# A change to a kernel

A Trainium2 kernel in Tile. Each change is traced through the code before it is run; then its result is given, and at the end why.

## The inputs

From the reference program:

~~~python
D_MODEL = 1024
BATCH = 1
SEQ = 256
DEPTH = 2
HEAD_DIM = 64
ATTN_Q_HEADS = 8
ATTN_KV_HEADS = 2
ATTN_GROUP = ATTN_Q_HEADS // ATTN_KV_HEADS
ATTN_WIDTH = ATTN_Q_HEADS * HEAD_DIM
ATTN_KV_WIDTH = ATTN_KV_HEADS * HEAD_DIM
WINDOW = 128
ATTN_BLOCK = 128
RWKV_HEADS = 8
RWKV_WIDTH = RWKV_HEADS * HEAD_DIM
DECAY_LORA = 64
ICLR_LORA = 64
GATE_LORA = 128
RWKV_SIZES = (RWKV_WIDTH, RWKV_WIDTH, RWKV_WIDTH, DECAY_LORA, ICLR_LORA, GATE_LORA)
RWKV_COLS = sum(RWKV_SIZES)
RWKV_LN_EPS = 64e-5
RET_HEADS = 8
RET_WIDTH = RET_HEADS * HEAD_DIM
RET_CHUNK = 128
ROPE_BASE = 10000.0
N_BRANCH = 3
IN_SIZES = (ATTN_WIDTH, ATTN_KV_WIDTH, ATTN_KV_WIDTH, RWKV_COLS,
            RET_WIDTH, RET_WIDTH, RET_WIDTH, RET_WIDTH, N_BRANCH * D_MODEL)
IN_WIDTH = sum(IN_SIZES)
D_FF = -((-8 * D_MODEL) // (3 * 256)) * 256
NORM_EPS = 1e-6
kernel_name = 'hybrid_swa_rwkv7_retention_block'
_drawn_inputs = setup_inputs
def setup_inputs(seed: int = 0) -> dict:
    key = jax.random.key(seed)
    ks = jax.random.split(key, 25)
    L = DEPTH
    def nrm(k, shape, scale):
        return jax.random.normal(k, shape, jnp.float32) * scale
    return {
        'x': nrm(ks[0], (BATCH, SEQ, D_MODEL), 1.0),
        'norm1_g': 1.0 + nrm(ks[1], (L, D_MODEL), 0.02),
        'w_in': nrm(ks[2], (L, D_MODEL, IN_WIDTH), D_MODEL ** -0.5),
        'attn_q_norm_g': 1.0 + nrm(ks[3], (L, HEAD_DIM), 0.02),
        'attn_k_norm_g': 1.0 + nrm(ks[4], (L, HEAD_DIM), 0.02),
        'attn_sinks': nrm(ks[5], (L, ATTN_Q_HEADS), 0.5),
        'w_attn_o': nrm(ks[6], (L, ATTN_WIDTH, D_MODEL), ATTN_WIDTH ** -0.5),
        'rwkv_shift_mu': jax.random.uniform(ks[7], (L, RWKV_COLS), jnp.float32),
        'rwkv_w0': jax.random.uniform(ks[8], (L, RWKV_WIDTH), jnp.float32, minval=-6.0, maxval=1.0),
        'rwkv_w2': nrm(ks[9], (L, DECAY_LORA, RWKV_WIDTH), 0.1 * DECAY_LORA ** -0.5),
        'rwkv_a0': nrm(ks[10], (L, RWKV_WIDTH), 0.1),
        'rwkv_a2': nrm(ks[11], (L, ICLR_LORA, RWKV_WIDTH), ICLR_LORA ** -0.5),
        'rwkv_g2': nrm(ks[12], (L, GATE_LORA, RWKV_WIDTH), GATE_LORA ** -0.5),
        'rwkv_k_k': 0.85 + nrm(ks[13], (L, RWKV_WIDTH), 0.02),
        'rwkv_k_a': 1.0 + nrm(ks[14], (L, RWKV_WIDTH), 0.02),
        'rwkv_r_k': nrm(ks[15], (L, RWKV_HEADS, HEAD_DIM), 0.1),
        'rwkv_lnx_g': 1.0 + nrm(ks[16], (L, RWKV_WIDTH), 0.02),
        'rwkv_lnx_b': nrm(ks[17], (L, RWKV_WIDTH), 0.02),
        'w_rwkv_o': nrm(ks[18], (L, RWKV_WIDTH, D_MODEL), RWKV_WIDTH ** -0.5),
        'w_ret_o': nrm(ks[19], (L, RET_WIDTH, D_MODEL), RET_WIDTH ** -0.5),
        'w_out': nrm(ks[20], (L, D_MODEL, D_MODEL), D_MODEL ** -0.5),
        'norm2_g': 1.0 + nrm(ks[21], (L, D_MODEL), 0.02),
        'w_ffn_gate': nrm(ks[22], (L, D_MODEL, D_FF), D_MODEL ** -0.5),
        'w_ffn_up': nrm(ks[23], (L, D_MODEL, D_FF), D_MODEL ** -0.5),
        'w_ffn_down': nrm(ks[24], (L, D_FF, D_MODEL), D_FF ** -0.5),
    }
def setup_inputs(seed=0):
    import zlib
    import numpy as np
    out = dict(_drawn_inputs(seed))
    spreads = {}
    factors = {'attn_q_norm_g': 8.0,
     'attn_k_norm_g': 8.0,
     'attn_sinks': 4.004,
     'rwkv_w2': 8.0,
     'rwkv_a0': 3.261,
     'rwkv_k_k': 8.0,
     'rwkv_k_a': 5.838,
     'rwkv_lnx_g': 6.147,
     'rwkv_lnx_b': 6.112}
    for name, (base, spread) in spreads.items():
        noise = np.random.default_rng([zlib.crc32(name.encode()), seed]).standard_normal(out[name].shape)
        drawn = base * np.exp(spread * noise) if base else spread * noise
        out[name] = jnp.asarray(drawn.astype(out[name].dtype))
    for name, factor in factors.items():
        out[name] = (out[name] * factor).astype(out[name].dtype)
    return out
~~~

## The kernel

This version passes the check below. Parts that the changes do not touch are left out, as marked.

~~~python
import heapq
import math
from contextlib import ExitStack, contextmanager
import numpy as np
import concourse.bass as bass
import concourse.tile as tile
from concourse import mybir
from concourse._compat import with_exitstack
F32 = mybir.dt.float32
F32R = mybir.dt.float32r
AF = mybir.ActivationFunctionType
ALU = mybir.AluOpType
AX = mybir.AxisListType
PSUM = bass.MemoryType.PSUM
L = 2
T = 256
D = 1024
H = 8
DFF = 2816
DECAY_C = -0.5 * float(np.exp(-0.5))
NEG = -1e30
NRAW, NWH, NWL, NR, NM, NS, NK = 3, 3, 3, 14, 5, 4, 5
AHEAD = 1
LAT_SAME, LAT_X, LAT_IN, LAT_SIDE, LAT_OUT, LAT_DMA, LAT_ISSUE = 130, 150, 250, 400, 200, 930, 1290
TAU, UCOLD, UWARM, UMIN = 2000, 0.45, 0.75, 0.6
_CONST = {}
# ... lines 27 to 29 left out
    cols = {}
# ... lines 31 to 69 left out
_INS = ["x", "norm1_g", "w_in", "attn_q_norm_g", "attn_k_norm_g", "attn_sinks", "w_attn_o",
# ... lines 71 to 74 left out
    def __init__(self, prog, name, eng):
        self._p, self._n, self._e = prog, name, eng
    def __getattr__(self, method):
        fn = getattr(self._e, method)
        def call(*args, **kw):
            self._p.add(self._n, method, fn, args, kw)
        return call
def _is_ap(a):
    return hasattr(a, "tensor") and hasattr(a, "ap")
class _Pool:
    def __init__(self, name, bufs, pool):
        self.name, self.bufs, self.pool = name, bufs, pool
class Program:
    def __init__(self, nc):
        self.nc, self.ops, self.acc, self.tiles, self.tags, self.bulk = nc, [], {}, {}, {}, False
        self.stream, self.split, self.urgent, self.unit, self.after = 0, False, False, 0, None
        self.bundle = None
    def engine(self, name, eng):
        return _Engine(self, name, eng)
    def tile(self, pool, *a, **k):
        bufs = k.get("bufs", pool.bufs)
        ap = pool.pool.tile(*a, **k)
        key = (pool.name, k.get("tag") or k["name"])
        q = self.stream if self.stream == 1 or pool.name in ("s", "sm", "pss") else 0
        self.tags.setdefault(key, [bufs, {}])[1].setdefault(q, []).append(ap.tensor.name)
        self.tiles[ap.tensor.name] = (key, q)
        return ap
    @contextmanager
    def together(self, share=1.0):
        self.bundle = [None, share]
        yield
        self.bundle = None
    def latest(self, stream):
        return max((i for i, o in enumerate(self.ops) if o["stream"] == stream and not o["bulk"] and o["eng"] == "DVE"), default=None)
    @staticmethod
    def region(ap):
        t = ap.tensor
        row = 1
        for n in t.shape[1:]:
            row *= n
        p0, f0 = divmod(ap.offset, row)
        ext = 0
        for st, n in list(ap.ap)[1:]:
            ext += abs(st) * (n - 1)
        return p0, p0 + list(ap.ap)[0][1], f0, f0 + ext + 1
    def cost(self, eng, method, args, kw, out, ins):
        n = 1
        for _, c in list(out.ap)[1:]:
# ... lines 123 to 130 left out
        src = any(_psum(a) for a in ins)
# ... lines 132 to 154 left out
    def dense(eng, method, args, kw):
        if eng != "PE":
            return 0.0
        a = args[1] if method == "transpose" else kw["lhsT"]
        return a.ap[0][1] / 128.0
# ... lines 160 to 168 left out
        def edge(j, kind):
            if j != i:
                preds[j] = max(preds.get(j, 0), kind)
# ... lines 172 to 203 left out
        self.ops.append(dict(eng=eng, calls=[(fn, args, kw)], preds=preds, touch=set(touched),
                             cost=cost, method=method, bulk=self.bulk and eng == "PE",
                             stream=self.stream, split=self.split, unit=self.unit, dense=self.dense(eng, method, args, kw),
                             urgent=self.urgent or (eng != "PE" and any(self.tiles[t][0][0] == "psg" for t in touched))))
    @staticmethod
    def lat(a, b, bulk=False):
        if a == b:
            return 0 if a in ("PE", "DMA") else LAT_SAME
        if b == "DMA":
            return LAT_ISSUE
        if a == "DMA":
            return LAT_DMA
        if a == "PE":
            return LAT_OUT
        if b == "PE":
            return LAT_IN if bulk else LAT_SIDE
        return LAT_X
# ... lines 221 to 257 left out
        def key(i):
            o = ops[i]
            if o["bulk"]:
                return (3 if util < UMIN else 1, bl[i])
            if o["urgent"]:
                return (4, bl[i])
            if o["split"]:
                if o["eng"] == "DMA":
                    return (3, -o["unit"])
                return (3 if o["unit"] <= cur + AHEAD else 1, -o["unit"])
            return (2, bl[i])
        def push(i):
            heapq.heappush(wait[ops[i]["eng"]], (est[i], i))
# ... lines 271 to 363 left out
    def emit(self, tc):
        order = self.order = self.schedule()
        with tc.manual_schedule():
            for i in order:
                for fn, args, kw in self.ops[i]["calls"]:
                    fn(*args, **kw)
def _psum(a):
    return a.space == PSUM
@with_exitstack
def hybrid_kernel(ctx: ExitStack, tc: tile.TileContext, A: dict, cst_d: bass.AP, out: bass.AP, layers=L):
    nc = tc.nc
    rec = Program(nc)
    TL = rec.tile
    V, S, P, G = rec.engine("DVE", nc.vector), rec.engine("ACT", nc.scalar), rec.engine("PE", nc.tensor), rec.engine("POOL", nc.gpsimd)
    dma = rec.engine("DMA", nc.sync).dma_start
    _, off = _constants()
    NC = cst_d.shape[1]
    pool = lambda name, bufs, **k: _Pool(name, bufs, ctx.enter_context(tc.tile_pool(name=name, bufs=bufs, **k)))
    cp = pool("const", 1)
# ... lines 383 to 397 left out
    RT = lambda shape, name: TL(r_p, shape, F32, tag="r", name=name)
    MT = lambda shape, name: TL(m_p, shape, F32, tag="m", name=name)
    ST = lambda shape, name: TL(s_p, shape, F32, tag="s", name=name)
    KT = lambda shape, name: TL(k_p, shape, F32, tag="k", name=name)
    PG = lambda shape, name: TL(ps_g, shape, F32, tag="g", name=name)
    PS = lambda shape, name: TL(ps_s, shape, F32, tag="s", name=name)
    def bc(ap, shape):
        return ap.to_broadcast(shape)
    def tt(out, a, b, op):
        V.tensor_tensor(out=out, in0=a, in1=b, op=op)
    def stt(out, a, sc, b, op0, op1):
        V.scalar_tensor_tensor(out=out, in0=a, scalar=sc, in1=b, op0=op0, op1=op1)
    def ts(out, a, s1, s2, op0, op1=None):
        if op1 is None:
            V.tensor_scalar(out=out, in0=a, scalar1=s1, scalar2=None, op0=op0)
        else:
            V.tensor_scalar(out=out, in0=a, scalar1=s1, scalar2=s2, op0=op0, op1=op1)
    def act(out, a, f, scale=1.0, bias=0.0, **k):
        S.activation(out=out, in_=a, func=f, scale=scale, bias=bias, **k)
    def mm(out, lhsT, rhs, start=True, stop=True):
        P.matmul(out, lhsT=lhsT, rhs=rhs, start=start, stop=stop)
    HR = (slice(0, 64), slice(64, 128))
    MUL, ADD, SUB, MAX = ALU.mult, ALU.add, ALU.subtract, ALU.max
    x_t = [TL(cp, [128, D], F32, name=f"x{i}") for i in range(2)]
    cst = TL(cp, [128, NC], F32, name="cst")
    def C(name):
        o, n = off[name]
        return cst[:, o:o + n]
    def load_g(src, l):
        g = MT([128, D], "gbc")
        for cb in range(2):
            rec.after = rec.latest(0)
            dma(out=g[:, cb * 512:(cb + 1) * 512], in_=bcast_rows(src, 512, l * D + cb * 512))
        rec.after = None
        return g
    def bcast_rows(src, n, o):
        return bass.AP(tensor=src.tensor, offset=src.offset + o, ap=[[0, 128], [1, n]])
    gbc = MT([128, D], "gbc")
    ni = off["ident"][1]
    for cb in range(2):
        rec.urgent, rec.split, rec.unit = cb == 0, cb == 1, 1.5
        c_ = slice(cb * 512, (cb + 1) * 512)
        dma(out=x_t[0][:, c_], in_=A["x"][0, 0:128, c_])
        dma(out=gbc[:, c_], in_=bcast_rows(A["norm1_g"], 512, cb * 512))
        if cb == 0:
            dma(out=cst[:, :ni], in_=cst_d[:, :ni])
        dma(out=x_t[1][:, c_], in_=A["x"][0, 128:256, c_])
    rec.split = False
    ident = C("ident")
    wcount = [-1]
    def wunit(src, nk, n):
        wcount[0] += 1
        s_, rec.split, rec.stream, rec.unit = rec.stream, True, 0, wcount[0]
        raw = TL(raw_p, [128, nk, n], F32, tag="raw", name="raw", bufs=NRAW)
        dma(out=raw, in_=src.rearrange("(k p) n -> p k n", p=128))
        wh = TL(wh_p, [128, nk, n], F32R, tag="wh", name="wh", bufs=NWH)
        S.copy(wh, raw)
        wl = TL(wl_p, [128, nk, n], F32R, tag="wl", name="wl", bufs=NWL)
        tt(wl, raw, wh.bitcast(F32), SUB)
        rec.split, rec.stream = False, s_
        return wh, wl
    def mm3(ps, xh, xl, wh, wl, first, last):
        mm(ps, xh, wh, first, False)
        mm(ps, xh, wl, False, False)
        mm(ps, xl, wh, False, last)
    def gemm_tok(w, lhs, nkt, n, ps, kt0=0, tot=None, tts=(0, 1)):
        tot = nkt if tot is None else tot
        nk = 1024 // n
        for u in range(0, nkt, nk):
            c = min(nk, nkt - u)
            wh, wl = wunit(w[u * 128:(u + c) * 128, :], c, n)
            for t in tts:
                for k in range(c):
                    kt = kt0 + u + k
                    xh, xl = lhs(kt, t)
                    rec.bulk = True
                    mm3(ps[t][:, :n], xh, xl, wh[:, k, :], wl[:, k, :], kt == 0, kt == tot - 1)
                    rec.bulk = False
    def lhs_of(tiles):
        def f(kt, t):
            h, lo = tiles[kt // 4]
            return (h[:, kt % 4, t * 128:(t + 1) * 128], lo[:, kt % 4, t * 128:(t + 1) * 128])
        return f
    def transposes(dst, src, n=4):
        for j in range(n):
            P.transpose(dst[:, j * 128:(j + 1) * 128], src[:, j * 128:(j + 1) * 128], ident)
    def split(pt, hi, lo):
        S.copy(hi, pt)
        tt(lo, pt, hi.bitcast(F32), SUB)
    def new_norm():
        st = {"ss": TL(sm_p, [128, 4], F32, tag="nss", name="nss"), "tiles": []}
        return st
    def norm_cb(st, cb):
        hi = TL(ht_p, [128, 4, T], F32R, tag="ht", name="hth")
        lo = TL(ht_p, [128, 4, T], F32R, tag="ht", name="htl")
        st["tiles"].append((hi, lo))
    def norm_part(st, g, t, cb):
        hi, lo = st["tiles"][cb]
        xs = x_t[t][:, cb * 512:(cb + 1) * 512]
        xg = ST([128, 512], "xg")
        tt(xg, xs, g[:, cb * 512:(cb + 1) * 512], MUL)
        pt = PS([128, 512], "ptn")
        transposes(pt, xg)
        split(pt.rearrange("p (k t) -> p k t", k=4),
              hi[:, :, t * 128:(t + 1) * 128], lo[:, :, t * 128:(t + 1) * 128])
        jk = ST([128, 512], "jk")
        act(jk, xs, AF.Square, accum_out=st["ss"][:, 2 * t + cb:2 * t + cb + 1])
    def norm_stats(st):
        sq = TL(sm_p, [128, 2], F32, tag="nsq", name="nsq")
        ss3 = st["ss"].rearrange("p (t c) -> p t c", t=2)
        tt(sq.rearrange("p (t o) -> p t o", o=1), ss3[:, :, 0:1], ss3[:, :, 1:2], ADD)
        ts(sq, sq, 1.0 / D, 1e-6, MUL, ADD)
        rs = TL(sm_p, [128, 2], F32, tag="nrs", name="nrs")
        G.tensor_tensor(out=rs, in0=sq, in1=C("mh")[:, :2], op=ALU.pow)
        hrs = TL(sm_p, [128, 2], F32, tag="nhrs", name="nhrs")
        ts(hrs, rs, 0.5, None, MUL)
        st["rs"], st["hrs"] = rs, hrs
    st = new_norm()
    for cb in range(2):
        norm_cb(st, cb)
        for i in range(2):
            norm_part(st, gbc, i, cb)
    dma(out=cst[:, ni:], in_=cst_d[:, ni:])
    norm_stats(st)
    vraw = ST([68, 128], "vraw")
    dma(out=vraw[0:28, :], in_=A["rwkv_shift_mu"].rearrange("l (c p) -> (l c) p", p=128))
    vo = {}
    for i, (nm, key) in enumerate([("w0", "rwkv_w0"), ("a0", "rwkv_a0"), ("kk", "rwkv_k_k"),
                                   ("ka", "rwkv_k_a"), ("rk", "rwkv_r_k")]):
        src = A[key]
        if nm == "rk":
            src = src.rearrange("l h n -> l (h n)")
        dma(out=vraw[28 + 8 * i:36 + 8 * i, :], in_=src.rearrange("l (c p) -> (l c) p", p=128))
        vo[nm] = 28 + 8 * i
    vec = TL(cp, [128, 68], F32, name="vec")
    pv = PS([128, 68], "pv")
    P.transpose(pv, vraw, ident[0:68, 0:68])
    S.copy(vec, pv)
    omu = TL(cp, [128, 28], F32, name="omu")
    ts(omu, vec[:, 0:28], -1.0, 1.0, MUL, ADD)
    hw = TL(cp, [128, 16], F32, name="hw")
    ts(hw, vec[:, 28:44], 0.5, None, MUL)
    nka = TL(cp, [128, 8], F32, name="nka")
    ts(nka, vec[:, vo["ka"]:vo["ka"] + 8], -1.0, None, MUL)
    oka = TL(cp, [128, 8], F32, name="oka")
    ts(oka, vec[:, vo["ka"]:vo["ka"] + 8], -1.0, 1.0, MUL, ADD)
    qng = TL(cp, [128, 2, 2, 64], F32, name="qng")
    snk = TL(cp, [128, 16], F32, name="snk")
    for l in range(L):
        dma(out=qng[:, l, 0, :], in_=bcast_rows(A["attn_q_norm_g"], 64, l * 64))
        dma(out=qng[:, l, 1, :], in_=bcast_rows(A["attn_k_norm_g"], 64, l * 64))
    dma(out=snk, in_=bcast_rows(A["attn_sinks"], 16, 0))
# ... lines 550 to 555 left out
    for l in range(layers):
        w_in = A["w_in"][l]
        hts = st["tiles"]
# ... lines 559 to 562 left out
        dma(out=wa2[0:64, :], in_=A["rwkv_w2"][l])
        dma(out=wa2[64:128, :], in_=A["rwkv_a2"][l])
        dma(out=g2, in_=A["rwkv_g2"][l])
        def proj_tok(c0, n, name):
            ps = [PG([128, n], name) for _ in range(2)]
            gemm_tok(w_in[:, c0:c0 + n], hT, 8, n, ps)
            return ps
# ... lines 570 to 582 left out
        def rope_T(ps, dstT, keep=None):
            for t in range(2):
                t1, t2 = rope(ps, t)
                if keep is not None and t == 0:
                    qr = keep
                else:
                    qr = ST([128, 512], "qr")
                tt(qr, t1, t2, ADD)
                pt = PS([128, 512], "ptr")
                transposes(pt, qr)
                S.copy(dstT[:, :, t * 128:(t + 1) * 128], pt.rearrange("p (k t) -> p k t", k=4))
        rec.stream = 2
# ... lines 595 to 597 left out
        rec.stream = 0
# ... lines 599 to 603 left out
        RB = TL(z_p, [128, T], F32, tag="RB", name="RB", bufs=1)
# ... lines 605 to 614 left out
        for u in (6, 2, 3, 0, 1, 4, 5):
# ... lines 616 to 637 left out
            if u == 6:
# ... lines 639 to 660 left out
                EI = TL(r_p, [128, 4, 4, 65], F32, tag="r", name="EI")
# ... lines 662 to 664 left out
                EN = RT([128, 4, T], "EN")
                act(EN, cum, AF.Exp, scale=-DECAY_C)
                PC = TL(sm_p, [128, 4, 4], F32, tag="PC", name="PC")
                S.copy(PC, EI[:, :, :, 64])
            rec.stream = 0
        ob = []
        def head_sums(src, name):
            ph = PS([128, 2, 4, 2], name)
            for p in range(4):
                for t in range(2):
                    mm(ph[:, t, p, :], src[:, p, t * 128:(t + 1) * 128], C("hsel"))
            return ph
        def rwkv_rest():
# ... lines 678 to 694 left out
            for i in range(2):
                pb = PS([128, 2, T], "pb")
                for j in range(2):
                    p = 2 * i + j
                    mm(pb[:, j, :], sel[:, 2 * p:2 * p + 2, :].rearrange("p a b -> p (a b)"), rin_b)
                for j in range(2):
                    p = 2 * i + j
                    stt(kkn[:, p, :], zk[:, p, :], vcol("kk", p), pb[:, j, :], MUL, MUL)
            k2 = RT([128, 4, T], "k2")
            for p in range(4):
                ts(k2[:, p, :], na[:, p, :], nka[:, l * 4 + p:l * 4 + p + 1], oka[:, l * 4 + p:l * 4 + p + 1], MUL, ADD)
            tt(k2, k2, zk, MUL)
            tt(na, na, kkn, MUL)
            X, BK = [None] * 4, []
            c4 = lambda ap: ap.rearrange("p (c t) -> p c t", c=4)
            for p in range(4):
                if p % 2 == 0:
                    BK.append(RT([128, 2, 4, 2, 64], "BK"))
                X[p] = RT([128, 2, 4, 128], "X")
                bk = BK[p // 2][:, p % 2]
                for par in range(2):
                    r_ = HR[par]
                    tt(bk[r_, :, par, :], c4(na[r_, p, :]), c4(EN[r_, p, :]), MUL)
                    tt(bk[r_, :, 1 - par, :], c4(k2[r_, p, :]), c4(EN[r_, p, :]), MUL)
                    tt(X[p][r_, par, :, 0:64], c4(kkn[r_, p, :]), EI[r_, p, :, 0:64], MUL)
                    tt(X[p][r_, par, :, 64:128], c4(zr[r_, p, :]), EI[r_, p, :, 1:65], MUL)
            GA = RT([128, 4, 4, 64], "GA")
            GR = RT([128, 4, 4, 64], "GR")
            BKT = [RT([128, 2, 4, 128], "BKT") for _ in range(2)]
            for p in range(4):
                bk = BK[p // 2][:, p % 2]
                pgs = [PS([128, 4, 128], "pg") for _ in range(2)]
                with rec.together(0.5):
                    for c in range(4):
                        for par in range(2):
                            r_ = HR[par]
                            mm(pgs[par][:, c, :], bk[r_, c].rearrange("p a b -> p (a b)"), X[p][r_, par, c, :])
                for par in range(2):
                    pg = pgs[par]
                    r_, q_ = HR[par], HR[1 - par]
                    gm = C("gmask")
                    tt(GA[r_, p], pg[r_, :, 0:64], bc(gm[r_, 0:64].unsqueeze(1), [64, 4, 64]), MUL)
                    tt(GR[r_, p], pg[r_, :, 64:128], bc(gm[r_, 64:128].unsqueeze(1), [64, 4, 64]), MUL)
                    tt(X[p][q_, par], pg[q_], bc(gm[q_].unsqueeze(1), [64, 4, 128]), MUL)
                pt = PS([128, 4, 128], "ptb")
                for c in range(4):
                    P.transpose(pt[:, c, :], bk[:, c].rearrange("p a b -> p (a b)"), ident)
                S.copy(BKT[p // 2][:, p % 2], pt)
            Y = RT([128, 32, 32], "Y")
            blk = lambda ap: ap.rearrange("p a c (h t) -> p t h (a c)", h=2)
            V.transpose(Y.rearrange("p t (h q) -> p t h q", h=2), blk(GA))
            Tt = RT([128, 32, 32], "Tt")
            G.memset(Tt, 0.0)
            V.tensor_copy(Tt.rearrange("p j i -> p (j i)")[:, 0:1024:33], bc(C("dlane"), [128, 32]))
            prod = RT([128, 31, 31], "prod")
            for m in range(31):
                n_, w_ = 31 - m, m + 1
                tt(prod[:, 0:n_, 0:w_], bc(Y[:, w_:32, m:m + 1], [128, n_, w_]), bc(Tt[:, m:m + 1, 0:w_], [128, n_, w_]), MUL)
                tt(Tt[:, w_:32, 0:w_], Tt[:, w_:32, 0:w_], prod[:, 0:n_, 0:w_], ADD)
            M = RT([128, 4, 4, 64], "M")
# ... lines 755 to 777 left out
            SV = [RT([128, 2, 4, 2, 64], "SV") for _ in range(2)]
            for t in range(2):
# ... lines 780 to 784 left out
                for c in range(2):
                    r_ = HR[c]
                    for par in range(2):
                        S.copy(SV[t][HR[1 - par], c, :, par, :], pv4[r_, :, par, :])
            for par in range(2):
                G.memset(SV[0][HR[par], 0, :, par, :], 0.0)
            rk = RT([128, 4, T], "rk")
            for p in range(4):
                stt(rk[:, p, :], zr[:, p, :], vcol("rk", p), k2[:, p, :], MUL, MUL)
            pbs = head_sums(rk, "pbs")
            bsum = TL(sm_p, [128, 2, 8], F32, tag="bsum", name="bsum")
            S.copy(bsum.rearrange("p t (a b) -> p t a b", b=2), pbs)
            yT = RT([128, 4, T], "yT")
            ysb = [RT([128, 8, 64], "ysb") for _ in range(2)]
            Sn = None
            for c in range(4):
                t, ci = c // 2, c % 2
                sv = SV[t][:, ci]
                pr = PS([128, 4, 64], "pr")
                for p in range(4):
                    for par in range(2):
                        mm(pr[HR[par], p, :], X[p][:, par, c, 0:64], sv[:, p, par, :])
                RS = ST([128, 4, 64], "RS")
                S.copy(RS, pr)
                py = PS([128, 4, 64], "py")
                with rec.together(0.6):
                    for p in range(4):
                        for par in range(2):
                            mm(py[HR[par], p, :], sv[:, p, par, :], X[p][:, par, c, 64:128], p == 0, False)
                pu = PS([128, 4, 64], "pu")
                for p in range(4):
                    for par in range(2):
                        mm(pu[HR[par], p, :], M[HR[par], p, c, :], RS[HR[par], p, :])
                S.copy(sv[HR[0], :, 0, :], pu[HR[0]])
                S.copy(sv[HR[1], :, 1, :], pu[HR[1]])
                if c < 3:
                    pd = PS([128, 4, 64], "pd")
                    for p in range(4):
                        for par in range(2):
                            mm(pd[HR[par], p, :], BKT[p // 2][:, p % 2, c, 64 * par:64 * par + 64], sv[:, p, par, :])
                    svn = SV[(c + 1) // 2][:, (c + 1) % 2]
                    if c == 0:
                        base = pd
                    else:
                        base = ST([128, 4, 64], "Sb")
                        tt(base, pd, Sn, ADD)
                    for par in range(2):
                        r_ = HR[par]
                        tt(svn[r_, :, par, :], base[r_], bc(PC[r_, :, c:c + 1], [64, 4, 64]), MUL)
                    if c < 2:
                        Sn = TL(sm_p, [128, 4, 64], F32, tag="Sn", name="Sn")
                        tt(Sn, base, bc(PC[:, :, c:c + 1], [128, 4, 64]), MUL)
                with rec.together(0.6):
                    for p in range(4):
                        for par in range(2):
                            mm(py[HR[par], p, :], sv[HR[par], p, par, :], GR[HR[par], p, c, :], False, p == 3)
                S.copy(yT[:, :, c * 64:(c + 1) * 64], py)
            lnx = MT([128, 2, 512], "lnx")
            rec.after = rec.latest(1)
            dma(out=lnx[:, 0, :], in_=bcast_rows(A["rwkv_lnx_g"], 512, l * 512))
            dma(out=lnx[:, 1, :], in_=bcast_rows(A["rwkv_lnx_b"], 512, l * 512))
            rec.after = None
            ob.extend([None, None])
            obh = TL(r_p, [128, 4, T], F32R, tag="r", name="obh")
            obl = TL(r_p, [128, 4, T], F32R, tag="r", name="obl")
            ob[:] = [obh, obl]
            for t in range(2):
                y = ysb[t]
                yf = y.rearrange("p h v -> p (h v)")
                pyt = PS([128, 512], "pyt")
                for p in range(4):
                    P.transpose(pyt[:, p * 128:(p + 1) * 128], yT[:, p, t * 128:(t + 1) * 128], ident)
                py3 = pyt.rearrange("p (h v) -> p h v", h=8)
                mu = TL(sm_p, [128, 8, 1], F32, tag="gmu", name="gmu")
                V.tensor_reduce(out=mu[:, :, 0], in_=py3, axis=AX.X, op=ADD)
                ts(mu, mu, -1.0 / 64, None, MUL)
                tt(y, py3, bc(mu, [128, 8, 64]), ADD)
                sq = ST([128, 8, 64], "gsq")
                act(sq, y, AF.Square)
                vr = TL(sm_p, [128, 8, 1], F32, tag="gvr", name="gvr")
                V.tensor_reduce(out=vr[:, :, 0], in_=sq, axis=AX.X, op=ADD)
                ts(vr, vr, 1.0 / 64, 64e-5, MUL, ADD)
                gr = TL(sm_p, [128, 8, 1], F32, tag="ggr", name="ggr")
                G.tensor_tensor(out=gr[:, :, 0], in0=vr[:, :, 0], in1=C("mh")[:, :8], op=ALU.pow)
                bv = ST([128, 8, 64], "bv")
                tt(bv, vt[:, t, :].rearrange("p (h v) -> p h v", h=8), bc(bsum[:, t, :].unsqueeze(2), [128, 8, 64]), MUL)
                bvf = bv.rearrange("p h v -> p (h v)")
                tt(bvf, bvf, lnx[:, 1, :], ADD)
# ... lines 873 to 879 left out
                transposes(pt, yf)
                split(pt.rearrange("p (k t) -> p k t", k=4), obh[:, :, t * 128:(t + 1) * 128], obl[:, :, t * 128:(t + 1) * 128])
        rec.stream = 1
        rwkv_rest()
        rec.stream = 0
        rec.stream = 3
        psq = proj_tok(0, 512, "aq")
        psk = proj_tok(512, 256, "akv")
        qs = [TL(m_p, [128, 2, 4, 128], F32R, tag="m", name="aqs") for _ in range(2)]
        ks = TL(z_p, [128, 2, T], F32R, tag="aks", name="aks", bufs=1)
        av = []
        for t in range(2):
            q = ST([128, 512], "q_sb")
            kv = TL(z_p, [128, 256], F32, tag="kv", name="kv")
            act(q, psq[t], AF.Copy, scale=rs[:, t:t + 1])
            act(kv, psk[t], AF.Copy, scale=rs[:, t:t + 1])
            av.append(kv)
            sq = ST([128, 512], "asq")
            ss = TL(sm_p, [128, 10], F32, tag="ass", name="ass")
            act(sq, q, AF.Square)
            V.tensor_reduce(out=ss[:, 0:8], in_=sq.rearrange("p (h v) -> p h v", h=8), axis=AX.X, op=ADD)
            sk = ST([128, 128], "ask")
            act(sk, kv[:, 0:128], AF.Square)
            V.tensor_reduce(out=ss[:, 8:10], in_=sk.rearrange("p (h v) -> p h v", h=2), axis=AX.X, op=ADD)
            ts(ss, ss, 1.0 / 64, 1e-6, MUL, ADD)
            rq_ = TL(sm_p, [128, 10], F32, tag="arq", name="arq")
            G.tensor_tensor(out=rq_, in0=ss, in1=C("mh")[:, :10], op=ALU.pow)
            q3 = q.rearrange("p (h v) -> p h v", h=8)
            tt(q3, q3, bc(rq_[:, 0:8].unsqueeze(2), [128, 8, 64]), MUL)
            qn = ST([128, 512], "qn")
            qn4 = qn.rearrange("p (g k v) -> p k g v", g=4, k=2)
            for kvh in range(2):
                tt(qn4[:, kvh], q3[:, kvh * 4:kvh * 4 + 4, :], bc(qng[:, l, 0:1, :], [128, 4, 64]), MUL)
            k3 = kv[:, 0:128].rearrange("p (h v) -> p h v", h=2)
            tt(k3, k3, bc(rq_[:, 8:10].unsqueeze(2), [128, 2, 64]), MUL)
            tt(k3, k3, bc(qng[:, l, 1:2, :], [128, 2, 64]), MUL)
            pt = PS([128, 512], "pta")
            transposes(pt, qn)
# ... lines 918 to 932 left out
        sink = snk[:, l * 8:l * 8 + 8]
        for t in range(2):
# ... lines 935 to 939 left out
            for g0 in range(0, 4, gs):
                for kvh in range(2):
                    pa = PS([128, gs, nk], "pas")
                    for g in range(gs):
                        mm(pa[:, g, :], qs[t][:, kvh, g0 + g, :], ks[:, kvh, 0:nk], True, False)
                        mm(pa[:, g, :], qs[t][:, kvh, g0 + g, :], klz[:, kvh, 0:nk], False, True)
                    tt(sc[kvh][:, g0:g0 + gs, :], pa, bc(am.unsqueeze(1), [128, gs, nk]), ADD)
            for kvh in range(2):
                V.tensor_reduce(out=mx[:, kvh * 4:kvh * 4 + 4], in_=sc[kvh], axis=AX.X, op=MAX)
            nm = TL(sm_p, [128, 8], F32, tag="anm", name="anm")
            stt(nm, mx, 0.125, sink, MUL, MAX)
            es = TL(sm_p, [128, 8], F32, tag="aes", name="aes")
            tt(es, sink, nm, SUB)
            ts(nm, nm, -1.0, None, MUL)
            act(es, es, AF.Exp)
            dn = TL(sm_p, [128, 8], F32, tag="adn", name="adn")
            for h in range(8):
                act(sc[h // 4][:, h % 4, :], sc[h // 4][:, h % 4, :], AF.Exp, scale=0.125,
                    bias=nm[:, h:h + 1], accum_out=dn[:, h:h + 1])
            tt(dn, dn, es, ADD)
            V.reciprocal(out=dn, in_=dn)
            pT = [MT([128, 8, 128], "pT") for _ in range(t + 1)]
            for kvh in range(2):
                for g in range(4):
                    h = kvh * 4 + g
                    act(sc[kvh][:, g, :], sc[kvh][:, g, :], AF.Copy, scale=dn[:, h:h + 1])
                for kc in range(t + 1):
                    pt = PS([128, 4, 128], "ptp")
# ... lines 968 to 980 left out
        rec.stream = 2
# ... lines 982 to 1007 left out
        for par in range(2):
# ... lines 1009 to 1045 left out
        rec.stream = 4
        mix = [TL(x_p, [128, D], F32, tag="mix", name="mix") for _ in range(2)]
        mts = []
        def gates(b, cb, new=ST):
            ps = proj_tok(4608 + b * 1024 + cb * 512, 512, "gt")
            tg = []
            for t in range(2):
                g_ = mix[t][:, cb * 512:(cb + 1) * 512] if b == 0 else new([128, 512], "tg")
                act(g_, ps[t], AF.Tanh, scale=hrs[:, t:t + 1])
                tg.append(g_)
            return tg
        def mix_part(b, w_o, tiles, cb, tg, last=False):
            lhs = lhs_of([tiles])
            ps = [PG([128, 512], "po") for _ in range(2)]
            gemm_tok(w_o[:, cb * 512:(cb + 1) * 512], lhs, 4, 512, ps)
            if last:
                hi = TL(ht_p, [128, 4, T], F32R, tag="ht", name="mth")
                lo = TL(ht_p, [128, 4, T], F32R, tag="ht", name="mtl")
                mts.append((hi, lo))
            for t in range(2):
                m_ = mix[t][:, cb * 512:(cb + 1) * 512]
                stt(tg[t], tg[t], 1.0, ps[t], ADD, MUL)
                if b != 0:
                    tt(m_, m_, tg[t], ADD)
                if last:
                    pt = PS([128, 512], "ptm")
                    transposes(pt, m_)
                    split(pt.rearrange("p (k t) -> p k t", k=4), hi[:, :, t * 128:(t + 1) * 128],
                          lo[:, :, t * 128:(t + 1) * 128])
        wa_o, wr_o = A["w_attn_o"][l], A["w_ret_o"][l]
        ga = [gates(0, cb) for cb in range(2)]
        for cb in range(2):
            mix_part(0, wa_o, (oah, oal), cb, ga[cb])
        for cb in range(2):
# ... lines 1080 to 1082 left out
        for cb in range(2):
            mix_part(1, A["w_rwkv_o"][l], tuple(ob), cb, tgs[cb], True)
        rec.stream = 0
        gbc = load_g(A["norm2_g"], l)
        st = new_norm()
        lhs = lhs_of(mts)
        w_out = A["w_out"][l]
        psx = [[PG([128, 512], "px") for _ in range(2)] for _ in range(2)]
        for kg in range(2):
            for cb in range(2):
                gemm_tok(w_out[kg * 512:(kg + 1) * 512, cb * 512:(cb + 1) * 512], lhs, 4, 512, psx[cb], kt0=4 * kg, tot=8)
                if kg == 1:
                    norm_cb(st, cb)
                    for t in range(2):
                        xs = x_t[t][:, cb * 512:(cb + 1) * 512]
                        stt(xs, psx[cb][t], 0.5, xs, MUL, ADD)
                        norm_part(st, gbc, t, cb)
        norm_stats(st)
        hT2 = lhs_of(st["tiles"])
        rs2 = st["rs"]
        if l + 1 < layers:
            gbc = load_g(A["norm1_g"], l + 1)
        ats = []
        for b in range(6):
            n = min(512, DFF - b * 512)
            pgs = [PG([128, n], "pfg") for _ in range(2)]
            gemm_tok(A["w_ffn_gate"][l][:, b * 512:b * 512 + n], hT2, 8, n, pgs)
            pus = [PG([128, n], "pfu") for _ in range(2)]
            gemm_tok(A["w_ffn_up"][l][:, b * 512:b * 512 + n], hT2, 8, n, pus)
            hi = TL(r_p, [128, n // 128, T], F32R, tag="r", name="ath")
            lo = TL(r_p, [128, n // 128, T], F32R, tag="r", name="atl")
            ats.append((hi, lo))
            for t in range(2):
# ... lines 1116 to 1119 left out
                transposes(pt, sl, n // 128)
                split(pt.rearrange("p (k t) -> p k t", t=128), hi[:, :, t * 128:(t + 1) * 128],
                      lo[:, :, t * 128:(t + 1) * 128])
        lhs = lhs_of(ats)
        wd = A["w_ffn_down"][l]
        psd = [[PG([128, 512], "pd") for _ in range(2)] for _ in range(2)]
        last = l + 1 == layers
        if not last:
            st = new_norm()
        for b in range(6):
            nkt = min(4, 22 - 4 * b)
            for cb in range(2):
                gemm_tok(wd[b * 512:b * 512 + nkt * 128, cb * 512:(cb + 1) * 512], lhs, nkt, 512, psd[cb], kt0=4 * b, tot=22)
                if b == 5:
                    if not last:
                        norm_cb(st, cb)
                    for t in range(2):
                        xs = x_t[t][:, cb * 512:(cb + 1) * 512]
                        tt(xs, psd[cb][t], xs, ADD)
                        if last:
                            dma(out=out[0, t * 128:(t + 1) * 128, cb * 512:(cb + 1) * 512], in_=xs)
                        else:
                            norm_part(st, gbc, t, cb)
        if not last:
            norm_stats(st)
    rec.emit(tc)
def kernel(**inputs):
    import concourse.bacc as _bacc
    import concourse.tile as _tile
    from concourse.bass_utils import run_bass_kernel_spmd as _run
    nc = _bacc.Bacc("TRN2", target_bir_lowering=False, num_devices=1)
    arrays, aps = {}, {}
    for name in _INS:
        a = np.ascontiguousarray(inputs[name])
        arrays[f"in_{name}_dram"] = a
        aps[name] = nc.dram_tensor(f"in_{name}_dram", a.shape, mybir.dt.from_np(a.dtype), kind="ExternalInput").ap()
    c, _ = _constants()
    arrays["in_const_dram"] = c
    cst = nc.dram_tensor("in_const_dram", c.shape, F32, kind="ExternalInput").ap()
    out = nc.dram_tensor("out_0_dram", (1, T, D), F32, kind="ExternalOutput").ap()
# ... lines 1160 to 1164 left out
~~~

## The check

Each version is built for the chip and then run in the instruction-level simulator with its race detector on. The run must end, and the outputs must be finite and agree with the reference within bounds. A version can fail by a data race, a semaphore race, a deadlock, NaN or inf, wrong values, a read of memory that it has not written, or a refusal by the build. The simulator fills memory that was never written with NaN and refuses most reads of bytes that still belong to an earlier tile. Tile gives a tile its slot at its first write; tiles of one tag take their slots in the order in which the code first writes them, while other ready work may be reordered; a deadlock over slots is found when the kernel is built.

## Change 1, to the kernel above

~~~diff
--- before.py
+++ after.py
@@ -423,25 +423,19 @@
     def C(name):
         o, n = off[name]
         return cst[:, o:o + n]
-    def load_g(src, l):
-        g = MT([128, D], "gbc")
-        for cb in range(2):
-            rec.after = rec.latest(0)
-            dma(out=g[:, cb * 512:(cb + 1) * 512], in_=bcast_rows(src, 512, l * D + cb * 512))
-        rec.after = None
-        return g
     def bcast_rows(src, n, o):
         return bass.AP(tensor=src.tensor, offset=src.offset + o, ap=[[0, 128], [1, n]])
-    gbc = MT([128, D], "gbc")
     ni = off["ident"][1]
-    for cb in range(2):
-        rec.urgent, rec.split, rec.unit = cb == 0, cb == 1, 1.5
-        c_ = slice(cb * 512, (cb + 1) * 512)
-        dma(out=x_t[0][:, c_], in_=A["x"][0, 0:128, c_])
-        dma(out=gbc[:, c_], in_=bcast_rows(A["norm1_g"], 512, cb * 512))
-        if cb == 0:
-            dma(out=cst[:, :ni], in_=cst_d[:, :ni])
-        dma(out=x_t[1][:, c_], in_=A["x"][0, 128:256, c_])
+    nraw = ST([16, 128], "nraw")
+    cols = lambda t, cb: dict(out=x_t[t][:, cb * 512:(cb + 1) * 512], in_=A["x"][0, t * 128:(t + 1) * 128, cb * 512:(cb + 1) * 512])
+    rec.urgent = True
+    dma(**cols(0, 0))
+    dma(out=cst[:, :ni], in_=cst_d[:, :ni])
+    dma(out=nraw, in_=A["norm1_g"].rearrange("l (c p) -> (l c) p", p=128))
+    dma(**cols(1, 0))
+    rec.urgent, rec.split, rec.unit = False, True, 1.5
+    dma(**cols(0, 1))
+    dma(**cols(1, 1))
     rec.split = False
     ident = C("ident")
     wcount = [-1]
@@ -484,6 +478,15 @@
     def split(pt, hi, lo):
         S.copy(hi, pt)
         tt(lo, pt, hi.bitcast(F32), SUB)
+    zero = ST([128, 128], "zero")
+    G.memset(zero, 0.0)
+    idle = PS([128, 512], "idle")
+    for _ in range(8):
+        mm(idle[:, 0:128], zero, zero)
+    gain = TL(cp, [128, 16], F32, name="gain")
+    pgn = PS([128, 16], "pgn")
+    P.transpose(pgn, nraw, ident[0:16, 0:16])
+    S.copy(gain, pgn)
     def new_norm():
         st = {"ss": TL(sm_p, [128, 4], F32, tag="nss", name="nss"), "tiles": []}
         return st
@@ -494,12 +497,13 @@
     def norm_part(st, g, t, cb):
         hi, lo = st["tiles"][cb]
         xs = x_t[t][:, cb * 512:(cb + 1) * 512]
-        xg = ST([128, 512], "xg")
-        tt(xg, xs, g[:, cb * 512:(cb + 1) * 512], MUL)
         pt = PS([128, 512], "ptn")
-        transposes(pt, xg)
-        split(pt.rearrange("p (k t) -> p k t", k=4),
-              hi[:, :, t * 128:(t + 1) * 128], lo[:, :, t * 128:(t + 1) * 128])
+        transposes(pt, xs)
+        for j in range(4):
+            gj = g[:, 4 * cb + j:4 * cb + j + 1]
+            h_ = hi[:, j, t * 128:(t + 1) * 128]
+            act(h_, pt[:, j * 128:(j + 1) * 128], AF.Copy, scale=gj)
+            stt(lo[:, j, t * 128:(t + 1) * 128], pt[:, j * 128:(j + 1) * 128], gj, h_.bitcast(F32), MUL, SUB)
         jk = ST([128, 512], "jk")
         act(jk, xs, AF.Square, accum_out=st["ss"][:, 2 * t + cb:2 * t + cb + 1])
     def norm_stats(st):
@@ -516,10 +520,11 @@
     for cb in range(2):
         norm_cb(st, cb)
         for i in range(2):
-            norm_part(st, gbc, i, cb)
+            norm_part(st, gain[:, 0:8], i, cb)
     dma(out=cst[:, ni:], in_=cst_d[:, ni:])
     norm_stats(st)
-    vraw = ST([68, 128], "vraw")
+    vraw = ST([84, 128], "vraw")
+    dma(out=vraw[68:84, :], in_=A["norm2_g"].rearrange("l (c p) -> (l c) p", p=128))
     dma(out=vraw[0:28, :], in_=A["rwkv_shift_mu"].rearrange("l (c p) -> (l c) p", p=128))
     vo = {}
     for i, (nm, key) in enumerate([("w0", "rwkv_w0"), ("a0", "rwkv_a0"), ("kk", "rwkv_k_k"),
@@ -529,9 +534,9 @@
             src = src.rearrange("l h n -> l (h n)")
         dma(out=vraw[28 + 8 * i:36 + 8 * i, :], in_=src.rearrange("l (c p) -> (l c) p", p=128))
         vo[nm] = 28 + 8 * i
-    vec = TL(cp, [128, 68], F32, name="vec")
-    pv = PS([128, 68], "pv")
-    P.transpose(pv, vraw, ident[0:68, 0:68])
+    vec = TL(cp, [128, 84], F32, name="vec")
+    pv = PS([128, 84], "pv")
+    P.transpose(pv, vraw, ident[0:84, 0:84])
     S.copy(vec, pv)
     omu = TL(cp, [128, 28], F32, name="omu")
     ts(omu, vec[:, 0:28], -1.0, 1.0, MUL, ADD)
@@ -705,41 +710,48 @@
                 ts(k2[:, p, :], na[:, p, :], nka[:, l * 4 + p:l * 4 + p + 1], oka[:, l * 4 + p:l * 4 + p + 1], MUL, ADD)
             tt(k2, k2, zk, MUL)
             tt(na, na, kkn, MUL)
-            X, BK = [None] * 4, []
+            X = [None] * 4
             c4 = lambda ap: ap.rearrange("p (c t) -> p c t", c=4)
+            for i in range(2):
+                pp = slice(2 * i, 2 * i + 2)
+                tt(na[:, pp], na[:, pp], EN[:, pp], MUL)
+                tt(k2[:, pp], k2[:, pp], EN[:, pp], MUL)
             for p in range(4):
-                if p % 2 == 0:
-                    BK.append(RT([128, 2, 4, 2, 64], "BK"))
                 X[p] = RT([128, 2, 4, 128], "X")
-                bk = BK[p // 2][:, p % 2]
                 for par in range(2):
                     r_ = HR[par]
-                    tt(bk[r_, :, par, :], c4(na[r_, p, :]), c4(EN[r_, p, :]), MUL)
-                    tt(bk[r_, :, 1 - par, :], c4(k2[r_, p, :]), c4(EN[r_, p, :]), MUL)
                     tt(X[p][r_, par, :, 0:64], c4(kkn[r_, p, :]), EI[r_, p, :, 0:64], MUL)
                     tt(X[p][r_, par, :, 64:128], c4(zr[r_, p, :]), EI[r_, p, :, 1:65], MUL)
             GA = RT([128, 4, 4, 64], "GA")
             GR = RT([128, 4, 4, 64], "GR")
+            gm = C("gmask")
+            for p in range(4):
+                pga, pgk = PS([128, 4, 128], "pg"), PS([128, 4, 128], "pgk")
+                with rec.together(0.6):
+                    for c in range(4):
+                        ck = slice(c * 64, (c + 1) * 64)
+                        for src, dst_ in ((na, (pga, pga)), (k2, (pgk, pgk))):
+                            for par in range(2):
+                                r_ = HR[par]
+                                o_ = r_ if src is na else HR[1 - par]
+                                mm(dst_[par][o_, c, :], src[r_, p, ck], X[p][r_, par, c, :])
+                tt(GA[:, p], pga[:, :, 0:64], bc(gm[:, 0:64].unsqueeze(1), [128, 4, 64]), MUL)
+                tt(GR[:, p], pga[:, :, 64:128], bc(gm[:, 64:128].unsqueeze(1), [128, 4, 64]), MUL)
+                for par in range(2):
+                    q_ = HR[1 - par]
+                    tt(X[p][q_, par], pgk[q_], bc(gm[q_].unsqueeze(1), [64, 4, 128]), MUL)
             BKT = [RT([128, 2, 4, 128], "BKT") for _ in range(2)]
-            for p in range(4):
-                bk = BK[p // 2][:, p % 2]
-                pgs = [PS([128, 4, 128], "pg") for _ in range(2)]
-                with rec.together(0.5):
-                    for c in range(4):
-                        for par in range(2):
-                            r_ = HR[par]
-                            mm(pgs[par][:, c, :], bk[r_, c].rearrange("p a b -> p (a b)"), X[p][r_, par, c, :])
-                for par in range(2):
-                    pg = pgs[par]
-                    r_, q_ = HR[par], HR[1 - par]
-                    gm = C("gmask")
-                    tt(GA[r_, p], pg[r_, :, 0:64], bc(gm[r_, 0:64].unsqueeze(1), [64, 4, 64]), MUL)
-                    tt(GR[r_, p], pg[r_, :, 64:128], bc(gm[r_, 64:128].unsqueeze(1), [64, 4, 64]), MUL)
-                    tt(X[p][q_, par], pg[q_], bc(gm[q_].unsqueeze(1), [64, 4, 128]), MUL)
-                pt = PS([128, 4, 128], "ptb")
-                for c in range(4):
-                    P.transpose(pt[:, c, :], bk[:, c].rearrange("p a b -> p (a b)"), ident)
-                S.copy(BKT[p // 2][:, p % 2], pt)
+            for i in range(2):
+                for src in (na, k2):
+                    pt = PS([128, 2, 2, 128], "ptb")
+                    for j in range(2):
+                        for d in range(2):
+                            P.transpose(pt[:, j, d, :], src[:, 2 * i + j, d * 128:(d + 1) * 128], ident)
+                    for par in range(2):
+                        o_ = HR[par] if src is na else HR[1 - par]
+                        cs = slice(64 * par, 64 * par + 64)
+                        for ci in range(2):
+                            S.copy(BKT[i].rearrange("p j (d c) v -> p j d c v", c=2)[o_, :, :, ci, cs], pt[HR[ci], :, :, cs])
             Y = RT([128, 32, 32], "Y")
             blk = lambda ap: ap.rearrange("p a c (h t) -> p t h (a c)", h=2)
             V.transpose(Y.rearrange("p t (h q) -> p t h q", h=2), blk(GA))
@@ -794,23 +806,22 @@
             pbs = head_sums(rk, "pbs")
             bsum = TL(sm_p, [128, 2, 8], F32, tag="bsum", name="bsum")
             S.copy(bsum.rearrange("p t (a b) -> p t a b", b=2), pbs)
-            yT = RT([128, 4, T], "yT")
             ysb = [RT([128, 8, 64], "ysb") for _ in range(2)]
             Sn = None
             for c in range(4):
                 t, ci = c // 2, c % 2
                 sv = SV[t][:, ci]
+                rr = HR[ci]
                 pr = PS([128, 4, 64], "pr")
                 for p in range(4):
                     for par in range(2):
                         mm(pr[HR[par], p, :], X[p][:, par, c, 0:64], sv[:, p, par, :])
                 RS = ST([128, 4, 64], "RS")
                 S.copy(RS, pr)
-                py = PS([128, 4, 64], "py")
-                with rec.together(0.6):
-                    for p in range(4):
-                        for par in range(2):
-                            mm(py[HR[par], p, :], sv[:, p, par, :], X[p][:, par, c, 64:128], p == 0, False)
+                py = PS([128, 8, 64], "py")
+                for p in range(4):
+                    for par in range(2):
+                        mm(py[rr, 2 * p + par, :], X[p][:, par, c, 64:128], sv[:, p, par, :], p == 0 and par == 0, False)
                 pu = PS([128, 4, 64], "pu")
                 for p in range(4):
                     for par in range(2):
@@ -834,11 +845,10 @@
                     if c < 2:
                         Sn = TL(sm_p, [128, 4, 64], F32, tag="Sn", name="Sn")
                         tt(Sn, base, bc(PC[:, :, c:c + 1], [128, 4, 64]), MUL)
-                with rec.together(0.6):
-                    for p in range(4):
-                        for par in range(2):
-                            mm(py[HR[par], p, :], sv[HR[par], p, par, :], GR[HR[par], p, c, :], False, p == 3)
-                S.copy(yT[:, :, c * 64:(c + 1) * 64], py)
+                for p in range(4):
+                    for par in range(2):
+                        mm(py[rr, 2 * p + par, :], GR[HR[par], p, c, :], sv[HR[par], p, par, :], False, p == 3 and par == 1)
+                S.copy(ysb[t][rr], py[rr])
             lnx = MT([128, 2, 512], "lnx")
             rec.after = rec.latest(1)
             dma(out=lnx[:, 0, :], in_=bcast_rows(A["rwkv_lnx_g"], 512, l * 512))
@@ -851,14 +861,10 @@
             for t in range(2):
                 y = ysb[t]
                 yf = y.rearrange("p h v -> p (h v)")
-                pyt = PS([128, 512], "pyt")
-                for p in range(4):
-                    P.transpose(pyt[:, p * 128:(p + 1) * 128], yT[:, p, t * 128:(t + 1) * 128], ident)
-                py3 = pyt.rearrange("p (h v) -> p h v", h=8)
                 mu = TL(sm_p, [128, 8, 1], F32, tag="gmu", name="gmu")
-                V.tensor_reduce(out=mu[:, :, 0], in_=py3, axis=AX.X, op=ADD)
+                V.tensor_reduce(out=mu[:, :, 0], in_=y, axis=AX.X, op=ADD)
                 ts(mu, mu, -1.0 / 64, None, MUL)
-                tt(y, py3, bc(mu, [128, 8, 64]), ADD)
+                tt(y, y, bc(mu, [128, 8, 64]), ADD)
                 sq = ST([128, 8, 64], "gsq")
                 act(sq, y, AF.Square)
                 vr = TL(sm_p, [128, 8, 1], F32, tag="gvr", name="gvr")
@@ -1083,7 +1089,6 @@
         for cb in range(2):
             mix_part(1, A["w_rwkv_o"][l], tuple(ob), cb, tgs[cb], True)
         rec.stream = 0
-        gbc = load_g(A["norm2_g"], l)
         st = new_norm()
         lhs = lhs_of(mts)
         w_out = A["w_out"][l]
@@ -1096,12 +1101,10 @@
                     for t in range(2):
                         xs = x_t[t][:, cb * 512:(cb + 1) * 512]
                         stt(xs, psx[cb][t], 0.5, xs, MUL, ADD)
-                        norm_part(st, gbc, t, cb)
+                        norm_part(st, vec[:, 68 + 8 * l:76 + 8 * l], t, cb)
         norm_stats(st)
         hT2 = lhs_of(st["tiles"])
         rs2 = st["rs"]
-        if l + 1 < layers:
-            gbc = load_g(A["norm1_g"], l + 1)
         ats = []
         for b in range(6):
             n = min(512, DFF - b * 512)
@@ -1126,9 +1129,9 @@
         last = l + 1 == layers
         if not last:
             st = new_norm()
-        for b in range(6):
-            nkt = min(4, 22 - 4 * b)
-            for cb in range(2):
+        for cb in range(2):
+            for b in range(6):
+                nkt = min(4, 22 - 4 * b)
                 gemm_tok(wd[b * 512:b * 512 + nkt * 128, cb * 512:(cb + 1) * 512], lhs, nkt, 512, psd[cb], kt0=4 * b, tot=22)
                 if b == 5:
                     if not last:
@@ -1139,7 +1142,7 @@
                         if last:
                             dma(out=out[0, t * 128:(t + 1) * 128, cb * 512:(cb + 1) * 512], in_=xs)
                         else:
-                            norm_part(st, gbc, t, cb)
+                            norm_part(st, gain[:, 8 * (l + 1):8 * (l + 2)], t, cb)
         if not last:
             norm_stats(st)
     rec.emit(tc)
~~~

### Trace

1. Hunks in order.
 - Prologue: drops `load_g`, `gbc` (tag "m"); adds `nraw` [16,128] (tag "s"), reissues the `x_t` and `cst` loads.
 - Warm-up: `zero` (tag "s"), `idle` (PSUM tag "s"), `gain` [128,16] (const), `pgn`.
 - `norm_part`: transposes `xs` itself and applies the gain after, per feature column, with `act` and `stt`.
 - `vraw`/`vec`: 68 to 84 rows, carrying norm2_g.
 - RWKV: `BK` removed; `na` and `k2` multiplied by `EN` in place; Gram products go to `pga`/`pgk`; `BKT` is built from `na`, `k2`.
 - Chunk loop: `yT` removed, `py` becomes [128,8,64] with tokens on partitions, copied to `ysb`.
 - Group norm reads `y` directly.
 - FFN down: `cb` outer, `b` inner.

2. Prologue. `rec.urgent` ends False and `rec.split` ends False, as after the old loop. The four `cols` calls cover (0,0), (1,0), (0,1), (1,1), so all of both `x_t` tiles. `cst[:, :ni]` is loaded before `ident` is used. `nraw` is written whole: 16 rows are (l c) with l=2, c=8. Closed.

3. Warm-up. `G.memset(zero, 0.0)` writes SBUF, legal for GpSimd. Eight matmuls write `idle[:, 0:128]` with start and stop; nothing reads `idle`, so no unwritten byte is reached. `P.transpose(pgn, nraw, ident[0:16, 0:16])` gives [128,16], and `S.copy(gain, pgn)` fills all of it. Closed.

4. `norm_part`. Is the gain on the right axis? Block j of `pt` holds features 128(4cb+j)+partition, tokens on the free axis. `gj = g[:, 4 * cb + j:...]` is [128,1] and indexes that chunk; for cb=1, j=3 it is column 7. Layer l of `gain` is 8l to 8l+7. `AF.Copy` with a pointer scale already occurs at `act(q, psq[t], AF.Copy, scale=rs[:, t:t+1])`. `stt` has one PSUM tensor, `pt`, plus SBUF `h_` and an SBUF scalar, which respects the Trainium skill's PSUM page limit of one PSUM tensor input for VectorE. The low part is pt·g − hi, as required.

5. `vec`. Rows 68 to 83 come from norm2_g; 28+40=68 rows come from the others, total 84, and `ident[0:84, 0:84]` matches. `vec[:, 68 + 8 * l:76 + 8 * l]` for l=1 is 76:84. Closed.

6. Gram products. For p, c, par=0: `na[0:64]` with `X[p][0:64, 0, c]` goes to `pga[0:64]`; `k2[0:64]` goes to `pgk[64:128]`. For par=1 the halves swap. The old `bk[r_, c]` had na in slot par and k2 in slot 1-par, so old `pg[r_]` equals `pga[r_]` and old `pg[q_]` equals `pgk[q_]`. Both halves of both tiles are written for four c before the three `tt` groups. Row tiles 0 and 64 share a bank here, but each quadrant receives one row tile only; the skill's measured error concerns one bank × quadrant. The write `X[p][q_, par]` covers the half that the products did not read.

7. `BKT`. `pt[:, j, d, :]` has partitions (ci, token) and columns channel. The copy takes `pt[HR[ci], :, :, cs]` into chunk 2d+ci, partitions `o_`, columns `cs`; both sides are [64,2,2,64]. na lands in `HR[par]`, k2 in `HR[1-par]`, as the old transpose of `bk` gave. Over par and source every byte is written. The in-place scaling is right for these readers.

8. Who else reads `na` or `k2` after scaling? The question is whether the unscaled `k2` is still needed. Old code: `tt(bk[r_, :, 1 - par, :], c4(k2[r_, p, :]), c4(EN[r_, p, :]), MUL)`, out of place, leaving `k2` alone. New: `tt(k2[:, pp], k2[:, pp], EN[:, pp], MUL)` for both i, overwriting all four p. Later, in printed unchanged code: `stt(rk[:, p, :], zr[:, p, :], vcol("rk", p), k2[:, p, :], MUL, MUL)`. The hunk headers either side (offset +12 after the Gram hunk, then `-794 +806`) show nothing altered between them. The read follows the overwrite in record order, so `rk` now holds r·r_k·k2·EN.

9. Does anything cancel `EN`? The inverse factor `EI` is applied into `X` (`tt(X[p][r_, par, :, 64:128], c4(zr...), EI[r_, p, :, 1:65], MUL)`) and, through `PC`, into the chunk state; `zr` itself is not changed by any printed line. So `head_sums(rk, "pbs")` sums a scaled product, `bsum` carries it, and `tt(bv, vt..., bc(bsum...))` makes the bonus term from it.

10. How large? `act(EN, cum, AF.Exp, scale=-DECAY_C)` with DECAY_C about −0.303 has a positive scale. Construction of `cum` is left out, but `PC` taken from `EI[:, :, :, 64]` shows decay accumulated per 64-token chunk, and `EN` is the inverse decay. With `rwkv_w0` in [-6,1], the per-token log decay ranges from near zero to about 0.6·0.73, so at the end of a chunk `EN` can reach around e^28. The bonus is wrong by factors from about one to 1e12, far beyond any tolerance. Squares near 1e30 remain below the fp32 ceiling, and the next norm rescales, so finite wrong values are the likelier form over inf.

11. `py`. Accumulation: `start` only at p=0, par=0; it clears the bits of the bank on quadrants `rr`. The other first writes find clear bits and overwrite; the `GR` matmuls add. For c=3, t=1, `rr` is 64:128, and `S.copy(ysb[t][rr], py[rr])` reads only the written half. Rows: output token = X column, value = `sv` column; the head index 2p+par matches `ysb` [128,8,64].

12. A second suspicion in the same loop: `mm(py[rr, 2 * p + par, :], GR[HR[par], p, c, :], sv[HR[par], p, par, :], ...)` uses row tile 0 for par=0 and row tile 64 for par=1, both into `rr` of one bank. The Trainium skill's PSUM page says TensorE writes from different row tiles into one bank × quadrant can raise a collision. The old form sent `HR[par]` to `HR[par]`, separate quadrants. This is a real hazard on the chip; whether the simulator's detector models it is not shown. It depends on overlap, unlike step 8.

13. Group norm: `tt(y, y, bc(mu...), ADD)` in place is elementwise same-address. FFN: for each cb, kt runs 0 to 21 (b=5 has nkt=2, kt 20 and 21), start at kt=0, stop at 21, then the b==5 block. `psd[cb]` are separate tiles. Closed.

14. Weighing: the overwrite of `k2` before `rk` holds on every schedule and corrupts both layers' bonus term. The row-tile sharing in `py` is possible but depends on what the detector checks. Forecast: the kernel builds, runs to the end and gives finite values that disagree with the reference.

Verdict before the run: it gives wrong values (chance of passing: 4 in 100).

### Result

The version failed with a data race.

~~~text
PsumBankConflict: PSUM bank conflict (core 0): PE WRITE(py_303) and the earlier PE WRITE(py_303) both use PSUM bank 6, partitions 0-31, and nothing orders them: the earlier instruction is PE instruction #1352 and engine PE is only synchronized with PE instructions through #1345. PSUM collision: two Tensor Engine matmuls from different row tiles (stationary operands at SBUF partitions 0 and 64, tiling mode 64x64) write the same PSUM bank quadrant (partitions 0-63 and 0-63) without ordering. The PE array runs different row tiles of one tiling mode concurrently; on trn2 this is NRT error 1004 (PSUM_COLLISION) at 4 or more fp32 columns per matmul and silently wrong sums at 1-2 columns.
Prior Instruction I-3831 :  PE Matmult out=[dt.float32@py_303_set:[[512, 64], [1, 64]]] in=[dt.float32@SV_292_set:[[1024, 64], [1, 64]], dt.float32@GR_268_set:[[1024, 64], [1, 64]]] start_tensor_calc=False stop_tensor_calc=False tile_size=(64, 64) tile_position=(0, 0) 
Current Instruction I-3839 :  PE Matmult out=[dt.float32@py_303_set+64:[[512, 64], [1, 64]]] in=[dt.float32@SV_292_set+65600:[[1024, 64], [1, 64]], dt.float32@GR_268_set+65536:[[1024, 64], [1, 64]]] start_tensor_calc=False stop_tensor_calc=False tile_size=(64, 64) tile_position=(64, 0) 
~~~

## Trying a fix

Step 12 found it: I-3831 and I-3839 are the `GR` matmuls of p=0, par 0 and 1, row tiles 0 and 64, both into `py_303`, bank 6. Odd heads need another PSUM tile. Step 8's scaled `k2` also needs `rk` taken earlier; opening matmuls must stay first.

~~~diff
--- before.py
+++ after.py
@@ -711,4 +711,10 @@
             tt(k2, k2, zk, MUL)
             tt(na, na, kkn, MUL)
+            rk = RT([128, 4, T], "rk")
+            for p in range(4):
+                stt(rk[:, p, :], zr[:, p, :], vcol("rk", p), k2[:, p, :], MUL, MUL)
+            pbs = head_sums(rk, "pbs")
+            bsum = TL(sm_p, [128, 2, 8], F32, tag="bsum", name="bsum")
+            S.copy(bsum.rearrange("p t (a b) -> p t a b", b=2), pbs)
             X = [None] * 4
             c4 = lambda ap: ap.rearrange("p (c t) -> p c t", c=4)
@@ -801,10 +807,4 @@
             for par in range(2):
                 G.memset(SV[0][HR[par], 0, :, par, :], 0.0)
-            rk = RT([128, 4, T], "rk")
-            for p in range(4):
-                stt(rk[:, p, :], zr[:, p, :], vcol("rk", p), k2[:, p, :], MUL, MUL)
-            pbs = head_sums(rk, "pbs")
-            bsum = TL(sm_p, [128, 2, 8], F32, tag="bsum", name="bsum")
-            S.copy(bsum.rearrange("p t (a b) -> p t a b", b=2), pbs)
             ysb = [RT([128, 8, 64], "ysb") for _ in range(2)]
             Sn = None
@@ -820,7 +820,8 @@
                 S.copy(RS, pr)
                 py = PS([128, 8, 64], "py")
-                for p in range(4):
-                    for par in range(2):
-                        mm(py[rr, 2 * p + par, :], X[p][:, par, c, 64:128], sv[:, p, par, :], p == 0 and par == 0, False)
+                with rec.together(0.6):
+                    for p in range(4):
+                        for par in range(2):
+                            mm(py[rr, 2 * p + par, :], X[p][:, par, c, 64:128], sv[:, p, par, :], p == 0 and par == 0, False)
                 pu = PS([128, 4, 64], "pu")
                 for p in range(4):
@@ -846,8 +847,12 @@
                         Sn = TL(sm_p, [128, 4, 64], F32, tag="Sn", name="Sn")
                         tt(Sn, base, bc(PC[:, :, c:c + 1], [128, 4, 64]), MUL)
-                for p in range(4):
-                    for par in range(2):
-                        mm(py[rr, 2 * p + par, :], GR[HR[par], p, c, :], sv[HR[par], p, par, :], False, p == 3 and par == 1)
+                pz = PS([128, 4, 64], "pz")
+                with rec.together(0.6):
+                    for p in range(4):
+                        mm(py[rr, 2 * p, :], GR[HR[0], p, c, :], sv[HR[0], p, 0, :], False, p == 3)
+                        mm(pz[rr, p, :], GR[HR[1], p, c, :], sv[HR[1], p, 1, :], p == 0, p == 3)
                 S.copy(ysb[t][rr], py[rr])
+                yodd = ysb[t][rr].rearrange("p (a b) v -> p a b v", b=2)[:, :, 1, :]
+                tt(yodd, yodd, pz[rr], ADD)
             lnx = MT([128, 2, 512], "lnx")
             rec.after = rec.latest(1)
~~~

Row tile 64 now writes only `pz`, row tile 0 only `py`; the vector add joins the odd heads. `rk` reads `k2` before `EN` scales it, and `together` likely keeps each opening matmul first. The late `pz` makes two PSUM tiles held at the chunk's end, as with `py` and `pd`; the early `rk` uses room that `BK` left. Slot limits in left-out lines and an unseen reader of scaled `na` or `k2` remain the risks, so a pass is likely. Chance of passing: 77 in 100.

The patched version passed the check.

The run confirms that the patched version passes; it was not run on a chip. The patch cures the conflict: row tile 64 writes `pz`, row tile 0 writes `py`, and the token-major output stays. It gives up adding the `GR` term of the odd heads to `py` inside PSUM, at the cost of a PSUM tile and a vector add. The earlier `rk` and the two `together` blocks were not tested alone; that `together` is needed to keep the opening matmuls first is a guess at left-out lines.

## Why change 1 failed

The deciding rule is in the message and on the Trainium skill's PSUM page: TensorE writes from different row tiles of one tiling mode into one bank × quadrant must be ordered by software. Different columns do not help.

A chip would be harmed too: each matmul writes 64 fp32 columns, and the page measured error 1004 from 4 columns up.

The original kernel's `GR` matmuls were protected from each other because `py[HR[par], p, :]` sent each of their row tiles to its own quadrants.

The trace in hindsight. Step 12 found the exact pair, then set it aside as possible: "depends on overlap" and "whether the simulator's detector models it is not shown". Step 14 ranked it below the value fault, and its forecast that the kernel runs to the end was false. The check states that the race detector is on and lists a data race among the failures. The race was reported before any output comparison.

Step 11 is right about the half that is read and the head index. Its account of the accumulation bits holds if the opening matmul is issued first, which the lines that form the edges, left out, would have to show. It does not look at row tiles, which step 12 then takes up.

Step 8 still stands by the code: `k2` was overwritten before `rk` read it. No run tested its numerical effect. The patched version does not have it, since `rk` is formed before `k2` is scaled.

Step 10's size is an estimate only, since the lines that form `cum` are left out; the claims of e^28 and of finite results were not established.

To carry over. When a change transposes a matmul's output so that operands at partitions 0 and 64 both write the same output half, list row tile, tiling mode, bank and quadrant for these matmuls; if two row tiles of one tiling mode meet in one bank quadrant without a wait or an explicit drain between them, treat it as a certain bank conflict, met before any output comparison.
